# A change to a kernel

A Trainium2 kernel in Tile. Each change is traced through the code before it is run; then its result is given, and at the end why.

## The inputs

From the reference program:

~~~python
D_MODEL = 1024
BATCH = 1
SEQ = 256
DEPTH = 1
N_HEADS = 8
QK_NOPE_DIM = 64
QK_ROPE_DIM = 32
V_HEAD_DIM = 64
Q_LORA_RANK = 256
KV_LORA_RANK = 256
ROPE_THETA = 10000.0
ATTN_WIDTH = N_HEADS * V_HEAD_DIM
Q_BLOCK = 128
FOURIER_GROUPS = 8
FOURIER_GROUP_DIM = 64
FOURIER_WIDTH = FOURIER_GROUPS * FOURIER_GROUP_DIM
N_BRANCHES = 2
N_EXPERT_GROUPS = 4
EXPERTS_PER_GROUP = 8
N_EXPERTS = N_EXPERT_GROUPS * EXPERTS_PER_GROUP
TOP_K_INNER = 2
D_EXPERT = 256
N_ADA = 6
EPS = 1e-6
IN_SIZES = (Q_LORA_RANK, KV_LORA_RANK, QK_ROPE_DIM, FOURIER_WIDTH, N_BRANCHES * D_MODEL)
IN_SPLITS = tuple(int(v) for v in np.cumsum(IN_SIZES)[:-1])
IN_COLS = int(sum(IN_SIZES))
DEPTH_2 = 2
GRID_W = 64
CTX_LEN = 256
HEAD_DIM = 64
NA_HEADS = D_MODEL // 2 // HEAD_DIM
NA_WIN_ROWS = 8
NA_WIN_COLS = 16
DIFF_HEAD_DIM = 64
DIFF_V_DIM = 2 * DIFF_HEAD_DIM
DIFF_HEADS = D_MODEL // 2 // DIFF_V_DIM
NA_WIDTH = NA_HEADS * HEAD_DIM
DIFF_QK_WIDTH = DIFF_HEADS * 2 * DIFF_HEAD_DIM
N_MOD = 9
def setup_inputs(seed=0):
    out = dict(first_inputs(seed))
    for name, value in second_inputs(seed + 1).items():
        if name != "x":
            out[name + "_2"] = value
    return out
def setup_inputs(seed=0):
    import zlib
    import numpy as np
    out = dict(_drawn_inputs(seed))
    spreads = {}
    factors = {'g_norm_mix': 8.0,
     'g_q_lat': 8.0,
     'g_kv_lat': 8.0,
     'b_gates': 8.0,
     'g_norm_ffn': 2.821,
     'b_router_group': 6.133,
     'b_router_expert': 8.0,
     'na_rpb_2': 6.134}
    for name, (base, spread) in spreads.items():
        noise = np.random.default_rng([zlib.crc32(name.encode()), seed]).standard_normal(out[name].shape)
        drawn = base * np.exp(spread * noise) if base else spread * noise
        out[name] = __import__('jax').numpy.asarray(drawn.astype(out[name].dtype))
    for name, factor in factors.items():
        out[name] = (out[name] * factor).astype(out[name].dtype)
    return out
~~~

## The kernel

This version passes the check below. Parts that the changes do not touch are left out, as marked.

~~~python
import math
from contextlib import ExitStack, contextmanager, nullcontext
import numpy as np
import concourse.bass as bass
import concourse.tile as tile
from concourse import mybir
F32 = mybir.dt.float32
F32R = mybir.dt.float32r
I32 = mybir.dt.int32
ALU = mybir.AluOpType
AF = mybir.ActivationFunctionType
AX = mybir.AxisListType
# ... lines 13 to 20 left out
def shape_constants():
# ... lines 22 to 35 left out
    slot = 128.0 * np.arange(16)[None, :] + np.arange(128)[:, None]
# ... lines 37 to 48 left out
    c["K_iota"] = np.broadcast_to(np.arange(256), (128, 256)).astype(f).copy()
# ... lines 50 to 56 left out
SMALL = (("b_sh1", "b_sc1"), ("g_mix",), ("g_q",), ("g_kv",), [f"g2_{i}{j}" for i in range(2) for j in range(3)], ("subln",),
         [f"conv{j}" for j in range(3)])
# ... lines 59 to 63 left out
class Pool:
    def __init__(self, p, bufs):
        self.p, self.bufs = p, bufs
    def tile(self, shape, dt, tag=None, name=None, bufs=1):
        tag = tag or name
        return self.p.tile(list(shape), dt, tag=tag, name=name or tag, bufs=self.bufs.get(tag, bufs))
class Turns:
    def __init__(self, *pools):
        self.n = {}
        self.use(*pools)
    def use(self, *pools):
        self.pools = [(p[0], p[2:]) for p in pools for _ in range(p[1])]
    def tile(self, shape, dt, tag):
        i = self.n.get(tag, 0)
        self.n[tag] = i + 1
        p, own = self.pools[i % len(self.pools)]
        return p.tile(shape, dt, tag=own[0] if own else tag)
class Joined:
    def __init__(self, *parts):
        self.parts = parts
    def __getitem__(self, idx):
        a, c = idx
        j = c.start // 256
        return self.parts[j][a, slice(c.start - 256 * j, c.stop - 256 * j)]
class Background:
    def __init__(self):
        self.q, self.done, self.frac, self.hold = [], set(), 0.0, 0
        self.ctx = nullcontext
    def add(self, name, gen):
        self.q.append((name, gen))
    def step(self, n=1.0):
        if self.hold:
            self.hold -= 1
            return
        self.frac += n
        while self.frac >= 1 and self.q:
# ... lines 100 to 102 left out
    def one(self):
        name, gen = self.q[0]
        try:
            with self.ctx():
                next(gen)
        except StopIteration:
            self.q.pop(0)
            self.done.add(name)
    def need(self, *names):
        while not all(n in self.done for n in names):
            self.one()
def body(tc, A, out, dbg=None, stop=None):
    nc = tc.nc
    V, S, P, PE = nc.vector, nc.scalar, nc.gpsimd, nc.tensor
# ... lines 117 to 121 left out
    def pool(stack, name, bufs=None, **k):
        return Pool(stack.enter_context(tc.tile_pool(name=name, bufs=1, **k)), bufs or {})
    cst = pool(es, "cst")
    xp = pool(es, "xp", dict(x=2))
    rawp = pool(es, "raw", dict(raw=RAW))
    bcp = pool(es, "bc", dict(bc=2))
    sm = pool(es, "sm", {})
    xhp = pool(es, "xh", dict(xh=2))
    psp = pool(es, "ps", dict(mm=4, fl=2, tr=2), space=bass.MemoryType.PSUM)
    drp = pool(es, "dr", {}, space=bass.MemoryType.DRAM)
    accp = pool(es, "acc", dict(acc=2))
    e0 = es.enter_context(ExitStack())
    c0p = pool(e0, "c0")
    nmm = [0, 6]
    def pmm(shape=(128, 512), dt=F32):
        nmm[0] = (nmm[0] + 1) % nmm[1]
        return psp.tile(shape, dt, tag="mm" if nmm[0] < 4 else "fl")
    def pfl(shape=(128, 512), dt=F32):
        return psp.tile(shape, dt, tag="fl")
    def ptr(shape=(128, 512), dt=F32):
        return psp.tile(shape, dt, tag="tr")
    def half(h):
        return slice(512 * h, 512 * h + 512)
    def tok(t):
        return slice(128 * t, 128 * t + 128)
# ... lines 147 to 149 left out
    for i in range(3):
        S.activation(cact[:, i, :], cc[:, i, :], AF.Silu)
    cs1 = c0p.tile([128, 8, 32], F32, name="cs1")
    cs2 = c0p.tile([128, 8, 32], F32, name="cs2")
    for t_, cols in ((cs1, [0]), (cs2, [1, 2])):
        V.memset(t_, 0.0)
        for i, ci in enumerate(cols):
# ... lines 157 to 176 left out
    where = {}
# ... lines 178 to 182 left out
    colv = cst.tile([128, ncol], F32, name="colv")
    def gcol(name):
        c0, n = where[name]
        return colv[:, c0:c0 + n]
    bg, fl = Background(), Background()
    rows = {}
    def gemv_pe(w2d, c0, st):
        ps = pmm()
        wv = w2d.rearrange("(p j) n -> p j n", j=8)
        for j in range(8):
            raw = rawp.tile([128, 1024], F32, tag="raw")
# ... lines 194 to 205 left out
        for pg in gemv_pe(w2d, c0, cs1 if n == 1 else cs2):
# ... lines 207 to 217 left out
    def gemv(w2d, c0, b1d, cidx, early):
        accs = []
        for _ in cidx:
            acc = accp.tile([128, 1024], F32, tag="acc")
# ... lines 222 to 225 left out
        for j in range(8):
            raw = (rawp if early else mrawp).tile([128, 1024], F32, tag="raw")
# ... lines 228 to 231 left out
    def section(name, w2d, c0, b1d, cidx, early=False):
        for accs in gemv(w2d, c0, b1d, cidx, early):
            yield
        for i, acc in enumerate(accs):
# ... lines 236 to 238 left out
            for h in range(2):
                hi = sm.tile([128, 512], F32R, tag="rhi")
                lo = sm.tile([128, 512], F32R, tag="rlo")
                S.copy(hi, acc[:, half(h)])
                V.tensor_tensor(lo, acc[:, half(h)], hi.bitcast(F32), op=ALU.subtract)
                ps = ptr((1, 512))
                PE.matmul(ps, one_r, hi, start=True, stop=False)
                PE.matmul(ps, one_r, lo, start=False, stop=True)
                S.copy(rs[:, half(h)], ps)
            P.dma_start(row, rs)
    def want(name, *a, pe=False, **k):
        bg.add(name, (section_pe if pe else section)(name, *a, **k))
# ... lines 251 to 254 left out
    def ab(nsh, nsc, i, g, tag):
        st = sm.tile([16, 128], F32, name="abst", bufs=2)
        nc.sync.dma_start(st[0:8], rows[nsh, i].rearrange("o (k p) -> (o k) p", p=128))
        nc.sync.dma_start(st[8:16], rows[nsc, i].rearrange("o (k p) -> (o k) p", p=128))
        ps = ptr((128, 16))
        PE.transpose(ps, st, ident[:16, :16])
        r = sm.tile([128, 2, 8], F32, name=tag, bufs=2)
        V.scalar_tensor_tensor(r[:, 0, :], ps[:, 8:16], 1.0, g, op0=ALU.add, op1=ALU.mult)
        V.tensor_copy(r[:, 1, :], ps[:, 0:8])
        return r
    def rsqrt(v, n):
        z = sm.tile([128, n], F32, name=f"rs_z{n}", bufs=3)
        w = sm.tile([128, n], F32, name=f"rs_w{n}", bufs=3)
        vs = [v]
        for i in range(2):
            q = sm.tile([128, n], F32, name=f"rs_q{i}{n}", bufs=3)
            vs.append(q)
        V.tensor_scalar(z.bitcast(I32), v.bitcast(I32), 1, None, op0=ALU.arith_shift_right)
        V.tensor_scalar(z.bitcast(I32), z.bitcast(I32), -1, 0x5f3759df, op0=ALU.mult, op1=ALU.add)
        for i in range(2):
            V.tensor_scalar(vs[i + 1], v, 0.25 ** (i + 1), None, op0=ALU.mult)
        for q in vs:
# ... lines 277 to 283 left out
    def rms(xt, perm=False):
        xh = xhp.tile([128, 1024], F32, tag="xh")
        r = rms_r(xt, xh)
        if perm:
            V.tensor_scalar(xh.rearrange("t (j p) -> t j p", j=8), xt.rearrange("t (p j) -> t j p", j=8), r, -0.125, op0=ALU.mult, op1=ALU.mult)
        else:
            for h in range(2):
                V.tensor_scalar(xh[:, half(h)], xt[:, half(h)], r, -0.125, op0=ALU.mult, op1=ALU.mult)
        return xh
    def rms_r(xt, tmp):
        ss = sm.tile([128, 2], F32, name="ss", bufs=3)
        for h in range(2):
            S.activation(tmp[:, half(h)], xt[:, half(h)], AF.Square, scale=1.0 / 32, accum_out=ss[:, h:h + 1])
# ... lines 297 to 299 left out
    def tr4(src, k0, nk=4, alloc=ptr):
        ps = alloc((128, nk, 128))
        for k in range(nk):
            PE.transpose(ps[:, k, :], src[:, 128 * (k0 + k):128 * (k0 + k) + 128], ident)
        return ps
    def affine(i, dst, src, a, b):
        if i % 2:
            return V.tensor_scalar(dst, src, a, b, op0=ALU.mult, op1=ALU.add)
        return S.activation(dst, src, AF.Identity, scale=a, bias=b)
    def split(src, hi, lo):
        S.copy(hi, src)
        return V.tensor_tensor(lo, src, hi.bitcast(F32), op=ALU.subtract)
    def xpair(w, ntok, tag="xT"):
# ... lines 313 to 328 stand in the diff
        return w2d[128 * k0:128 * (k0 + nk), c0:c0 + n].rearrange("(k p) n -> p k n", p=128)
    def wtile(w, w2d, k0, nk, c0, n, rawp=rawp):
        ws = w2d if isinstance(w2d, tuple) else (w2d,)
        step = 1024 // (n * len(ws)) or 1
        res = []
        for k in range(0, nk, step):
            m = min(step, nk - k)
            raw = rawp.tile([128, m, n * len(ws)], F32, tag="raw")
            for j, src in enumerate(ws):
                nc.sync.dma_start(raw[:, :, n * j:n * j + n], wrows(src, k0 + k, m, c0, n))
            hi = w.tile([128, m, n * len(ws)], F32R, tag="whi")
            lo = w.tile([128, m, n * len(ws)], F32R, tag="wlo")
            split(raw, hi, lo)
            res += [(hi[:, i], lo[:, i]) for i in range(m)]
        return res
    def mm3(ps, xh, xl, wh, wl, start, stop):
        PE.matmul(ps, xh, wh, start=start, stop=False)
        PE.matmul(ps, xh, wl, start=False, stop=False)
        PE.matmul(ps, xl, wh, start=False, stop=stop)
    @contextmanager
    def after(*ops):
        with ExitStack() as st_:
            for op in ops:
                st_.enter_context(tc.issue_after(op.ins))
            yield
    def tick(rate):
        bg.step(rate)
        fl.step(FLD)
    def proj(w, xT, w2d, c0, n, groups, rate=0.0, pre=None, blocks=None, ws=None):
        blocks = blocks or list(range(0, len(xT), 4))
        last = blocks[-1] + 3
        res = {}
        ws = ws or {}
        for g, tts in enumerate(groups):
            for t in tts:
                res[t] = pmm((128, n))
            for kb in blocks:
                if g == 0:
                    tick(rate)
                    if kb not in ws:
                        ws[kb] = wtile(w, w2d, kb, 4, c0, n)
                for i in range(4):
                    for t in tts:
                        xh, xl = xT[kb + i]
                        mm3(res[t], xh[:, tok(t)], xl[:, tok(t)], *ws[kb][i], kb + i == blocks[0], kb + i == last and pre is None)
# ... lines 374 to 379 stand in the diff
        if s is None:
            V.tensor_tensor(tm, ps, gate[:, cs_], op=ALU.mult)
        else:
            V.scalar_tensor_tensor(tm, ps, s, gate[:, cs_], op0=ALU.mult, op1=ALU.mult)
        V.tensor_tensor(xt[:, cs_], xt[:, cs_], tm, op=ALU.add)
    w_ada, b_ada, w_fin, b_fin = A["w_ada"][0], A["b_ada"][0], A["w_ada_final"], A["b_ada_final"]
    mw, mb = A["mod_w_2"], A["mod_b_2"]
    x = [xp.tile([128, 1024], F32, tag="x") for _ in range(2)]
    ab1 = cst.tile([128, 2, 8], F32, name="ab1")
    bm = sm.tile([128, 8], F32, name="bm")
    for s_ in (1, 0):
        for ps in gemv_pe(w_ada, 1024 * s_, cs1):
            pass
        cp = sm.tile([128, 512], F32, tag=("rlo", "rhi")[s_])
        S.copy(cp, ps)
        if s_:
# ... lines 396 to 401 left out
            ps = ptr((128, ncol))
            PE.transpose(ps, stag, ident[:ncol, :ncol])
            V.tensor_copy(colv, ps)
            tri_r = c0p.tile([128, 128], F32R, tag="stag")
            V.tensor_copy(tri_r, tri)
            V.scalar_tensor_tensor(bm, gcol("b_sc1"), 1.0, gcol("g_mix"), op0=ALU.add, op1=ALU.mult)
        pk = ptr((128, 4, 2))
        for k in range(4):
            PE.matmul(pk[:, k, :], cp[:, tok(k)], sel[:, :, 0], start=True, stop=True)
        ps = pk.rearrange("p k h -> p h k")
        dst = ab1[:, 1 - s_, :].rearrange("p (h k) -> p h k", h=2)
        if s_:
            V.tensor_tensor(dst, ps, gcol("g_mix").rearrange("p (h k) -> p h k", h=2), op=ALU.mult)
            V.tensor_tensor(ab1[:, 0, :], ab1[:, 0, :], bm, op=ALU.add)
        else:
            V.tensor_tensor(dst, ps, gcol("b_sh1").rearrange("p (h k) -> p h k", h=2), op=ALU.add)
    srcs = {"a": (w_ada, b_ada, [0]), "f": (w_fin, b_fin, [0]), "m": (mw[0], mb[0], [1, 2])}
    for n, src, s_, on_pe in FIRST:
        w_, b_, ci = srcs[src]
        want(n, w_, 1024 * s_, b_, ci, **{"pe" if on_pe else "early": True})
    for i in range(2):
        for s_ in range(0 if i else 3, 9):
            want(f"m{i}_{s_}", mw[i], 1024 * s_, mb[i], [1, 2] if i == 0 and s_ < 5 else [1])
    e1 = es.enter_context(ExitStack())
    w = pool(e1, "w1", dict(whi=4, wlo=4, xTh=2, xTl=2, zn=2, qk=2, pr=2, pT=3, acc=1))
    w_in = A["w_in"][0]
    ws = {kb: wtile(w, w_in, kb, 4, 0, 512) for kb in (0, 4)}
    uT = norm_T(w, x, ab1, pmm)
# ... lines 430 to 434 left out
    split(brow, bh, bl)
# ... lines 436 to 446 left out
    parts = []
    rest = 2 * math.pi
    for _ in range(3):
        e = math.floor(math.log2(rest)) - 7
        q = math.floor(rest / 2.0 ** e) * 2.0 ** e
        parts.append(q)
        rest -= q
    parts.append(float(np.float32(rest)))
    MAGIC = 12582912.0
    for i, shift in enumerate([math.pi / 2, 0.0]):
# ... lines 457 to 459 left out
        V.tensor_scalar(kk, kk, MAGIC, None, op0=ALU.add)
# ... lines 461 to 476 left out
        V.tensor_tensor(ta, x1, cb, op=ALU.mult)
        V.tensor_tensor(tb, x2, sb, op=ALU.mult)
        V.tensor_tensor(td, x2, cb, op=ALU.mult)
        V.tensor_tensor(te, x1, sb, op=ALU.mult)
        V.tensor_tensor(dst[:, :, :, 0:16], ta, tb, op=ALU.subtract)
        V.tensor_tensor(dst[:, :, :, 16:32], td, te, op=ALU.add)
    bg.hold = 2
# ... lines 484 to 497 left out
    V.tensor_scalar(ss, ss, EPS, None, op0=ALU.add)
# ... lines 499 to 503 left out
    znT = accp.tile([128, 4, 256], F32, tag="acc")
    c0 = where["g_q"][0]
    for t in range(2):
        ps = tr4(zn[t], 0)
# ... lines 508 to 526 left out
        ps = pmm()
# ... lines 528 to 530 left out
        ps = pmm()
# ... lines 532 to 537 left out
    fin = [xhp.tile([128, 512], F32, tag="xh") for _ in range(2)]
    for t in range(2):
        S.copy(fin[t], psf[t])
    cs = accp.tile([128, 2, 512], F32, tag="acc")
# ... lines 542 to 544 left out
        ps = pmm()
# ... lines 546 to 556 left out
    def gate_chunk(g):
# ... lines 558 to 560 left out
        pss = proj(w, uT, w_in, 1056 + 512 * g, 512, [[0, 1]], R1, pre)
# ... lines 562 to 565 left out
    for hp in range(4):
        pTs = []
        for h in (2 * hp, 2 * hp + 1):
# ... lines 569 to 578 left out
            bg.step(BGH)
# ... lines 580 to 584 left out
            for t in range(2):
                ex = S.activation(pr[:, t, :], ps[:, t, :], AF.Exp, scale=scale, bias=nm[:, t:t + 1], accum_out=sums[:, t:t + 1])
# ... lines 587 to 589 left out
            pp = ptr((128, 2, 256))
# ... lines 591 to 594 left out
            if h % 2:
                S.copy(pT, pp)
# ... lines 597 to 599 left out
        po = pmm((128, 256))
# ... lines 601 to 605 left out
        split(po, *pair)
# ... lines 607 to 609 left out
    for h in range(2):
        for t in range(2):
            gh = gates[t].rearrange("p (b n) -> p b n", b=2)[:, :, half(h)]
            with tc.issue_after(ex.ins):
                S.activation(gh, gh, AF.Sigmoid)
# ... lines 615 to 621 left out
    bg.need("sh2", "sc2")
# ... lines 623 to 628 left out
    V.scalar_tensor_tensor(A2, A2, 1.0, g2, op0=ALU.add, op1=ALU.mult)
    mrg = [w.tile([128, 1024], F32, tag="qk"[t] + "f") for t in range(2)]
    mT = xpair(w, 256)
    for h in range(2):
        pa = proj(w, aT, A["w_branch_attn"][0], 512 * h, 512, [[0, 1]], R1)
        pf = proj(w, fT, A["w_branch_fourier"][0], 512 * h, 512, [[0, 1]], R1)
        for t in range(2):
            tm = w.tile([128, 512], F32, tag="pr")
            V.tensor_tensor(mrg[t][:, half(h)], pa[t], gates[t][:, 512 * h:512 * h + 512], op=ALU.mult)
            V.tensor_tensor(tm, pf[t], gates[t][:, 1024 + 512 * h:1536 + 512 * h], op=ALU.mult)
            V.tensor_tensor(mrg[t][:, half(h)], mrg[t][:, half(h)], tm, op=ALU.add)
            ps = tr4(mrg[t], 4 * h)
            split(ps, mT[h][0][:, :, tok(t)], mT[h][1][:, :, tok(t)])
    bg.need("gt1")
    gt1 = bcrow("gt1")
    mT = percol(mT)
    for h in range(2):
        po = proj(w, mT, A["w_out"][0], 512 * h, 512, [[0], [1]] if h else [[0, 1]], R1)
        for t in range(2):
            resid(w, x[t], half(h), po[t], gt1)
    bg.need("m0_0", "m0_1")
    mdc = ab("m0_0", "m0_1", 1, gcol("g2_00"), "md1")
    e1.close()
    if stop == "h1":
        dbg2("h", x)
        return es.close()
    ff = pool(es, "ff", dict(whi=FFB, wlo=FFB, xTh=2, xTl=2), side="right")
    xcp = pool(es, "xc", dict(xc=2), side="right")
    e2 = es.enter_context(ExitStack())
    w = pool(e2, "w2", dict(raw=EW, Sg=2, yh=YB, yl=YB, XG=XGN, csg=3))
    nmm[1] = 4
    ering = Turns((rawp, RAW), (w, EW), (accp, 2, "acc"))
    xc = [xcp.tile([128, 1024], F32, tag="xc") for _ in range(2)]
    tT = [w.tile([128, 4, 256], F32, tag="raw") for _ in range(2)]
    tT_d = drp.tile([128, 8, 256], F32, name="tT_d")
    xq = [(w.tile([128, 1024], F32R, name=f"xqh{t}"), w.tile([128, 1024], F32R, name=f"xql{t}")) for t in range(2)]
    slotid = w.tile([128, 16], F32, name="slotid")
    nc.sync.dma_start(slotid, A["K_misc"][:, 512 + NROW + 4:])
    xhs, affs = [], []
    for t in range(2):
        xh = rms(x[t], perm=True)
        for b in range(2):
            ps = tr4(xh, 4 * b)
# ... lines 672 to 674 left out
        xhs.append(xh)
    for t in range(2):
        nc.sync.dma_start(xc[t], A["ctx_2"][0, tok(t), :])
    def st(shape, name):
        return w.tile(shape, F32, name=name)
# ... lines 680 to 690 left out
        V.tensor_reduce(mx, v, axis=AX.X, op=ALU.max)
        V.tensor_tensor(oh, v, bro(mx, n), op=ALU.is_equal)
        V.tensor_tensor(oh, oh, rowc(desc, n), op=ALU.mult)
        mi = st([128, 2], name + "i")
        V.tensor_reduce(mi, oh, axis=AX.X, op=ALU.max)
        V.tensor_tensor(oh, oh, bro(mi, n), op=ALU.is_equal)
# ... lines 697 to 712 left out
    ps = ptr((128, 3, 32))
# ... lines 714 to 722 left out
    V.tensor_tensor(dsl, dsl, ovf, op=ALU.add)
# ... lines 724 to 730 left out
    with after(*affs):
        for t in range(2):
            split(xhs[t], *xq[t])
    def router_rest():
        dia = w.tile([128, 4, 128], F32, tag="csg")
        V.tensor_tensor(dia, ident.rearrange("p (o n) -> p o n", o=1).to_broadcast([128, 4, 128]),
                        dd.rearrange("p (a o) -> p a o", o=1).to_broadcast([128, 4, 128]), op=ALU.mult)
        pd = pmm()
        PE.matmul(pd, ones, dia.rearrange("p a n -> p (a n)"), start=True, stop=True)
        S.copy(drow, pd.rearrange("p (i n) -> p i n", i=2))
# ... lines 741 to 743 left out
        V.tensor_tensor(e2_, m2, m1, op=ALU.subtract)
# ... lines 745 to 747 left out
        V.tensor_reduce(den, gex, axis=AX.X, op=ALU.add)
# ... lines 749 to 773 left out
        V.tensor_scalar(tmp, a0, s1, None, op0=ALU.is_equal)
        return V.scalar_tensor_tensor(dst, a1, s2, tmp, op0=ALU.is_equal, op1=ALU.add)
    def load_gu(e_gate, e_up, b):
        raw = ering.tile([128, 2, 2, 256], F32, tag="raw")
# ... lines 778 to 780 left out
    def load_dn(e_down, s_):
        raw = ering.tile([128, 1024], F32, tag="raw")
        nc.sync.dma_start(raw, e_down.rearrange("(p s) n -> p s n", s=2)[:, s_])
        return raw
    def hidden(pg, wcol, pre="", bufs=2):
        sg = w.tile([128, 256], F32, tag=pre + "sg", bufs=bufs)
        S.activation(sg, pg[:, 0:256], AF.Silu)
        hh = w.tile([128, 2, 128], F32, tag=pre + "hh", bufs=bufs)
# ... lines 789 to 791 left out
    def hidden_T(hh, pre="", bufs=2):
        ps = ptr((128, 2, 128))
        for s_ in range(2):
            PE.transpose(ps[:, s_, :], hh[:, s_, :], ident)
        hT = w.tile([128, 2, 128], F32, tag=pre + "hT", bufs=bufs)
        V.tensor_copy(hT, ps)
        return hT
    def gather(g):
        for t in range(2):
            tmp = w.tile([128, 256], F32, tag="oh2")
            Sg = w.tile([128, 256], F32R, tag="Sg")
            last = onehot(Sg, tmp, iota, iota, ddg[:, t, g:g + 1], ddg[:, 2 + t, g:g + 1])
# ... lines 804 to 817 left out
        ps = ptr((128, 2, 2))
# ... lines 819 to 827 left out
    def overflow():
        most = nc.values_load(cnt_i[0:1, 0:1], min_val=0, max_val=T)
        with tc.If(most > CAP):
# ... lines 831 to 841 left out
            with tc.For_i(0, NE, 1) as e:
# ... lines 843 to 850 left out
                gu = [s_[ed].rearrange("o (p j) n -> p (o j) n", j=8) for s_ in (wg_, wu_)]
                dn_ = wd_[ed].rearrange("o (p s) n -> p (o s) n", s=2)
                for t in range(2):
                    pg = ptr()
                    for k in range(8):
# ... lines 856 to 860 left out
                        PE.matmul(pg.rearrange("p (g n) -> p g n", g=2), ot, ow, start=k == 0, stop=k == 7)
                    hT = hidden_T(hidden(pg, we[:, t:t + 1], "o_", 1), "o_", 1)
                    for h in range(2):
                        py = ptr()
                        for f in range(2):
                            ow = w.tile([128, 512], F32, tag="o_w", bufs=2)
                            nc.sync.dma_start(ow, dn_[:, f, half(h)])
                            PE.matmul(py, hT[:, f, :], ow, start=f == 0, stop=f == 1)
                        resid(w, x[t], half(h), py, gt2, tag="o_w")
    hid = drp.tile([128, 22, 256], F32, name="hid")
    def ctx_up():
        wg, wu = A["ffn_w_gate_2"][0, 0], A["ffn_w_up_2"][0, 0]
        for fc in range(0, 22, 2):
            pss = []
            for src in (wg, wu):
                ps = pfl((128, 2, 256))
                ws = wtile(ff, src, 0, 8, 128 * fc, 256, ering)
                for s_ in range(2):
                    for k, (wh, wl) in enumerate(ws):
                        xh, xl = cT[k]
                        PE.matmul(ps[:, s_, :], wh[:, tok(s_)], xh, start=k == 0, stop=False)
                        PE.matmul(ps[:, s_, :], wh[:, tok(s_)], xl, start=False, stop=False)
                        PE.matmul(ps[:, s_, :], wl[:, tok(s_)], xh, start=False, stop=k == 7)
                pss.append(ps)
                if src is wg:
                    sg = w.tile([128, 2, 256], F32, tag="csg")
                    S.activation(sg, ps, AF.Silu)
                    yield
            V.tensor_tensor(sg, pss[1], sg, op=ALU.mult)
            P.dma_start(hid[:, fc:fc + 2, :], sg)
            yield
    hhs = []
    def expert_down(p):
        wdn = [[load_dn(wd_[e], s_) for e in (2 * p, 2 * p + 1)] for s_ in range(2)]
        hT = hidden_T(hhs[p])
# ... lines 896 to 899 left out
        for h in range(2):
            py = pmm()
            for f in range(2):
                for i in range(2):
                    sl = slice(64 * i, 64 * i + 64)
                    PE.matmul(py[sl, :], hT[:, f, sl], wdn[f][i][:, half(h)], start=f == 0, stop=f == 1)
            ys.append([w.tile([128, 512], F32R, tag=tag) for tag in ("yh", "yl")])
            split(py, *ys[h])
        for h in range(2):
            for t in range(2):
                ps = pmm()
                for i in range(2):
                    PE.matmul(ps, ST[:, tok(t)], ys[h][i], start=i == 0, stop=i == 1)
                resid(w, x[t], half(h), ps, gt2, tag="csg")
    Ss, XGs = [[] for _ in range(8)], [[] for _ in range(8)]
    for g in range(8):
        ins = gather(g)
        if g == 0:
            with after(ins[0]):
                router_rest()
                cT = norm_T(ff, xc, mdc)
            fl.add("up", ctx_up())
        slot_weights(g)
        XG = XGs[g]
        for pl in range(2):
            p = 2 * g + pl
            if p == PIF:
                overflow()
                ering.use((rawp, RAW), (w, EW), (accp, 2, "acc"), (xhp, 2, "xh"))
            if p == 14:
                ering.use((rawp, RAW), (w, EW))
            if p == 10:
                bg.need("scf", "shf")
                ering.use((rawp, RAW), (w, EW), (xhp, 2, "xh"))
                scb, shb = (accp.tile([128, 1024], F32, tag="acc") for _ in range(2))
                gfb = ering.tile([128, 1024], F32, tag="raw")
                for dst, src in ((scb, rows["scf", 0]), (shb, rows["shf", 0]), (gfb, A["g_norm_final"].rearrange("(o n) -> o n", o=1))):
                    nc.sync.dma_start(dst, src.to_broadcast([128, 1024]))
                V.scalar_tensor_tensor(scb, scb, 1.0, gfb, op0=ALU.add, op1=ALU.mult)
                V.tensor_scalar(scb, scb, -0.125, None, op0=ALU.mult)
                mdx = ab("m0_0", "m0_1", 0, gcol("g2_00"), "md0")
            es_ = (2 * p, 2 * p + 1)
            wgu = [[load_gu(wg_[e], wu_[e], b) for e in es_] for b in range(4)]
            pg = pmm()
            for k in range(8):
                for i in range(2):
                    sl = slice(64 * i, 64 * i + 64)
                    PE.matmul(pg[sl, :].rearrange("p (g n) -> p g n", g=2), XG[k][:, 128 * pl + 64 * i:128 * pl + 64 * i + 64],
                              wgu[k // 2][i][:, :, k % 2, :], start=k == 0, stop=k == 7)
            hhs.append(hidden(pg, wslot[:, p:p + 1]))
            fl.step(FLR)
            if p >= LAG:
                expert_down(p - LAG)
            fl.step(FLR)
            if "shf" not in bg.done:
                bg.step(BGE)
    for p in range(16 - LAG, 16):
        expert_down(p)
        fl.step(FLR)
    fl.need("up")
    def final_norm():
        for t in range(2):
            xh = xhp.tile([128, 1024], F32, tag="xh")
            r = rms_r(x[t], xh)
            for h in range(2):
                V.scalar_tensor_tensor(xh[:, half(h)], x[t][:, half(h)], r, scb[:, half(h)], op0=ALU.mult, op1=ALU.mult)
                V.tensor_tensor(x[t][:, half(h)], xh[:, half(h)], shb[:, half(h)], op=ALU.add)
    def ctx_down():
        for h in range(2):
            ps = [pfl() for _ in range(2)]
            for f in range(0, 22, 2):
                hr = rawp.tile([128, 2, 256], F32, tag="raw")
                nc.sync.dma_start(hr, hid[:, f:f + 2, :])
                hi, lo = (w.tile([128, 2, 256], F32R, tag="csg") for _ in range(2))
                split(hr, hi, lo)
                for k, (wh, wl) in enumerate(wtile(wp, A["ffn_w_down_2"][0, 0], f, 2, 512 * h, 512)):
                    for t in range(2):
                        mm3(ps[t], hi[:, k, tok(t)], lo[:, k, tok(t)], wh, wl, f + k == 0, f + k == 21)
                yield
            if h == 0:
                bg.need("m0_2")
# ... lines 981 to 994 stand in the diff
                for t in range(2):
                    V.tensor_tensor(hs[t], pu[t], hs[t], op=ALU.mult)
            else:
                pgu = [pmm() for _ in range(2)]
                for kb in (0, 4):
                    tick(rate)
                    for k, (wh, wl) in enumerate(wtile(wp, (wg, wu), kb, 4, 128 * fc, 256)):
                        xh, xl = xT[kb + k]
                        for t in range(2):
                            mm3(pgu[t], xh[:, tok(t)], xl[:, tok(t)], wh, wl, kb + k == 0, kb + k == 7)
                for t in range(2):
                    S.activation(hs[t][:, 0:256], pgu[t][:, 0:256], AF.Silu)
                    V.tensor_tensor(hs[t][:, 0:256], pgu[t][:, 256:512], hs[t][:, 0:256], op=ALU.mult)
            for s2 in range(0, nf, 2):
                pt = ptr((128, 2, 256))
# ... lines 1010 to 1063 stand in the diff
    fl.add("down", ctx_down())
    for _ in range(FL0):
        fl.one()
# ... lines 1067 to 1079 stand in the diff
    lv = mrawp.tile([128, 4, 64], F32, tag="raw")
    nc.sync.dma_start(lv.rearrange("p a d -> p (a d)"), A["diff_lambda_2"].rearrange("o a d -> o (a d)").to_broadcast([128, 256]))
    lp = w.tile([128, 2, 64], F32, name="lp")
    V.tensor_tensor(lp, lv[:, 0:4:2, :], lv[:, 1:4:2, :], op=ALU.mult)
    ls = w.tile([128, 2], F32, name="ls")
    V.tensor_reduce(ls, lp, axis=AX.X, op=ALU.add)
    S.activation(ls, ls, AF.Exp)
# ... lines 1087 to 1090 left out
    V.tensor_scalar(subg, gcol("subln"), 1.0 - lam_init, None, op0=ALU.mult)
    rt = w.tile([128, 2, 2, 32], F32, name="rt2")
    nc.sync.dma_start(rt, A["K_rope2"].rearrange("(t p) i f -> p t i f", p=128))
    colout = w.tile([128, 64], I32, name="colout")
    nc.sync.dma_start(colout, A["K_colout"])
    flip = w.tile([128, 128], F32, name="flip")
# ... lines 1097 to 1110 stand in the diff
                continue
            tk = xhp.tile([128, 512], F32, tag="xh")
            if n[1] == "b" and t < 2:
                x1, x2 = (ps.rearrange("p (h f two) -> p h f two", two=2, f=32)[:, :, :, i] for i in range(2))
                d1, d2 = (tk.rearrange("p (h f two) -> p h f two", two=2, f=32)[:, :, :, i] for i in range(2))
                cb, sb = (rt[:, t, i:i + 1, :].to_broadcast([128, 8, 32]) for i in range(2))
# ... lines 1117 to 1122 left out
            else:
                S.copy(tk, ps)
            pt = tr4(tk, 0)
            V.tensor_copy((qT if n[0] == "q" else kT)[n][:, :, tok(t)], pt)
    qkv("kb", 2048)
    qkv("qb", 1536)
# ... lines 1129 to 1132 left out
    for h in range(4):
        pT = xcp.tile([128, 4, 256], F32, tag="xc")
        for t in range(2):
            prs, rs = [], []
            for m in range(2):
                ps = pmm()
                ms = slice(64 * m, 64 * m + 64)
                PE.matmul(ps, qT["qb"][ms, h, tok(t)], kT["kb"][ms, h, :], start=True, stop=True)
# ... lines 1141 to 1145 left out
                S.activation(pr, ps, AF.Exp, scale=0.125, bias=nm, accum_out=su)
# ... lines 1147 to 1152 left out
            S.copy(pT[:, :, tok(t)], tr4(prs[0], 0))
        po = pmm((128, 2, 128))
# ... lines 1155 to 1157 left out
        for t in range(2):
            S.activation(dn[t][:, tok(h)], po[:, t, :], AF.Square, scale=128.0 ** -0.5, accum_out=ss8[:, 4 * t + h:4 * t + h + 1])
# ... lines 1160 to 1163 left out
    mT = xpair(w, 256)
    V.tensor_scalar(ss8, ss8, EPS, None, op0=ALU.add)
    r8 = rsqrt(ss8, 8)
    for t in range(2):
        for h in range(4):
            V.tensor_scalar(dn[t][:, tok(h)], dn[t][:, tok(h)], r8[:, 4 * t + h:4 * t + h + 1], -0.125, op0=ALU.mult, op1=ALU.mult)
        ps = tr4(dn[t], 0)
        u = ff.tile([128, 4, 128], F32, tag="u", bufs=2)
        V.tensor_scalar(u, ps, subg, None, op0=ALU.mult)
        split(u, mT[1][0][:, :, tok(t)], mT[1][1][:, :, tok(t)])
    rpb = A["na_rpb_2"]
    for hp in range(4):
        pTs = [xcp.tile([128, 4, 256], F32, tag="xc") for _ in range(2)]
# ... lines 1177 to 1187 left out
        for t in range(2):
            for i in range(2):
                ps = pmm()
                ms = slice(64 * i, 64 * i + 64)
                j0 = 2 - 2 * t
                PE.matmul(ps, qT["qa"][ms, hp, tok(t)], kT["ka"][ms, hp, :], start=True, stop=False)
# ... lines 1194 to 1199 left out
                S.activation(pr, ps, AF.Exp, scale=0.125, bias=nm, accum_out=su)
                V.reciprocal(su, su)
                V.tensor_scalar(pr, pr, su, None, op0=ALU.mult)
                S.copy(pTs[i][:, :, tok(t)], tr4(pr, 0))
        po = pmm((128, 256))
        for c in range(4):
            for i in range(2):
                h = 2 * hp + i
                PE.matmul(po[64 * i:64 * i + 64, :], vv["va"][c][:, 64 * h:64 * h + 64], pTs[i][:, c, :], start=c == 0, stop=c == 3)
        split(po, mT[0][0][:, hp, :], mT[0][1][:, hp, :])
# ... lines 1210 to 1271 stand in the diff
    V.tensor_scalar(fgb, fgb, -0.125, None, op0=ALU.mult)
    for t in range(2):
        xh = xhp.tile([128, 1024], F32, tag="xh")
        r = rms_r(x[t], xh)
# ... lines 1276 to 1281 stand in the diff
BGH = 1.5
# ... lines 1283 to 1289 stand in the diff
        'w_branch_attn', 'w_branch_fourier', 'b_gates', 'w_out', 'g_norm_ffn', 'w_router_group', 'b_router_group',
        'w_router_expert', 'b_router_expert', 'w_expert_gate', 'w_expert_up', 'w_expert_down', 'w_ada_final',
        'b_ada_final', 'g_norm_final', 'c_2', 'ctx_2', 'c_ctx_2', 'mod_w_2', 'mod_b_2', 'norm_g_2', 'ffn_w_gate_2',
        'ffn_w_up_2', 'ffn_w_down_2', 'attn_w_in_2', 'attn_w_out_2', 'na_rpb_2', 'diff_lambda_2', 'diff_subln_g_2',
        'conv_w_in_2', 'conv_w_out_2', 'conv_w_2', 'final_g_2']
_OUTS = [((1, 256, 1024), 'float32')]
def kernel(**inputs):
    import concourse.bacc as _bacc
    import concourse.tile as _tile
    from concourse.bass_utils import run_bass_kernel_spmd as _run
    nc = _bacc.Bacc("TRN2", target_bir_lowering=False, num_devices=1)
    arrays, A = {}, {}
# ... lines 1302 to 1304 left out
    for name, a in given.items():
        arrays[f"in_{name}_dram"] = a
        A[name] = nc.dram_tensor(f"in_{name}_dram", a.shape, mybir.dt.from_np(a.dtype), kind="ExternalInput").ap()
    shape, dtype = _OUTS[0]
    out = nc.dram_tensor("out_0_dram", shape, mybir.dt.from_np(np.dtype(dtype)), kind="ExternalOutput").ap()
# ... lines 1310 to 1313 left out
~~~

## The check

Each version is built for the chip and then run in the instruction-level simulator with its race detector on. The run must end, and the outputs must be finite and agree with the reference within bounds. A version can fail by a data race, a semaphore race, a deadlock, NaN or inf, wrong values, a read of memory that it has not written, or a refusal by the build. The simulator fills memory that was never written with NaN and refuses most reads of bytes that still belong to an earlier tile. Tile gives a tile its slot at its first write; tiles of one tag take their slots in the order in which the code first writes them, while other ready work may be reordered; a deadlock over slots is found when the kernel is built.

## Change 1, to the kernel above

~~~diff
--- before.py
+++ after.py
@@ -313,16 +313,26 @@
         return [(w.tile([128, 4, ntok], F32R, tag=tag + "h"), w.tile([128, 4, ntok], F32R, tag=tag + "l")) for _ in range(2)]
     def percol(pairs):
         return [(hi[:, k, :], lo[:, k, :]) for hi, lo in pairs for k in range(4)]
-    def norm_T(w, xx, mod, alloc=ptr, wu=None):
-        pairs = xpair(w, 256)
+    def norm_steps(pairs, w, xx, mod, alloc=ptr):
         for t in range(2):
             xh = rms(xx[t])
             for b in range(2):
+                yield
                 ps = tr4(xh, 4 * b, alloc=alloc)
-                u = (wu or w).tile([128, 4, 128], F32, tag="u", bufs=2)
+                u = w.tile([128, 4, 128], F32, tag="u", bufs=2)
                 for k in range(4):
                     affine(k, u[:, k, :], ps[:, k, :], mod[:, 0, 4 * b + k:4 * b + k + 1], mod[:, 1, 4 * b + k:4 * b + k + 1])
                 last = split(u, pairs[b][0][:, :, tok(t)], pairs[b][1][:, :, tok(t)])
+        return last
+    def norm_T(w, xx, mod, alloc=ptr, wx=None):
+        pairs = xpair(wx or w, 256)
+        steps = norm_steps(pairs, w, xx, mod, alloc)
+        while True:
+            try:
+                next(steps)
+            except StopIteration as end:
+                last = end.value
+                break
         bg.ctx = lambda: tc.issue_after(last.ins)
         return percol(pairs)
     def wrows(w2d, k0, nk, c0, n):
@@ -374,6 +384,24 @@
             if pre is not None:
                 for t in tts:
                     pre(res[t])
+        return res
+    def proj_turns(w, xT, parts, n, tail, rate=0.0, blocks=(0, 4)):
+        res = [[pmm((128, n)) for _ in parts] for t in range(2)]
+        items = [(kb, j) for kb in blocks for j in range(len(parts))]
+        if blocks[-1] == blocks[0] + 4 and tail == len(items):
+            items = [(kb, j) for j in range(len(parts)) for kb in blocks]
+        ws = {}
+        def block(kb, j, tts):
+            for i in range(4):
+                for t in tts:
+                    xh, xl = xT[kb + i]
+                    mm3(res[t][j], xh[:, tok(t)], xl[:, tok(t)], *ws[kb, j][i], kb == blocks[0] and i == 0, kb == blocks[-1] and i == 3)
+        for n_, (kb, j) in enumerate(items):
+            tick(rate)
+            ws[kb, j] = wtile(w, parts[j][0], kb, 4, parts[j][1], n)
+            block(kb, j, (0, 1) if n_ < len(items) - tail else (0,))
+        for kb, j in items[len(items) - tail:]:
+            block(kb, j, (1,))
         return res
     def resid(w, xt, cs_, ps, gate, s=None, tag="pr", bufs=2):
         tm = w.tile([128, 512], F32, tag=tag, bufs=bufs)
@@ -981,14 +1009,19 @@
                 gate = bcrow("m0_2", 1)
             for t in range(2):
                 resid(w, xc[t], half(h), ps[t], gate, 0.5)
-    def ffn(i, f, xT, gate, rate):
+    def ffn(i, f, xT, gate, rate, between=None):
         wg, wu, wd = A["ffn_w_gate_2"][i, f], A["ffn_w_up_2"][i, f], A["ffn_w_down_2"][i, f]
         hT = []
         for fc in range(0, 22, 4):
             nf = min(4, 22 - fc)
             hs = [w.tile([128, 512], F32, tag="sg", bufs=3) for _ in range(2)]
-            if nf == 4:
-                pg = proj(wp, xT, wg, 128 * fc, 512, [[0, 1]] if fc else [[0], [1]], rate)
+            if fc == 0:
+                res = proj_turns(wp, xT, [(wg, 0), (wu, 0)], 512, 4, rate)
+                for t in range(2):
+                    S.activation(hs[t], res[t][0], AF.Silu)
+                    V.tensor_tensor(hs[t], res[t][1], hs[t], op=ALU.mult)
+            elif nf == 4:
+                pg = proj(wp, xT, wg, 128 * fc, 512, [[0, 1]], rate)
                 for t in range(2):
                     S.activation(hs[t], pg[t], AF.Silu)
                 pu = proj(wp, xT, wu, 128 * fc, 512, [[0, 1]], rate)
@@ -1010,54 +1043,46 @@
                 for t in range(2):
                     for s_ in range(2):
                         PE.transpose(pt[:, s_, tok(t)], hs[t][:, tok(s2 + s_)], ident)
-                hi = w.tile([128, 2, 256], F32R, tag="hTh")
-                lo = w.tile([128, 2, 256], F32R, tag="hTl")
+                hi, lo = htile(2)
                 split(pt, hi, lo)
                 hT += [(hi[:, s_], lo[:, s_]) for s_ in range(2)]
-        if callable(gate):
-            gate = gate()
+        if between:
+            between()
+        gate = gate()
         ps = [[pmm() for _ in range(2)] for _ in range(2)]
         ws = []
+        def down(t, h, k):
+            mm3(ps[t][h], hT[k][0][:, tok(t)], hT[k][1][:, tok(t)], ws[k][0][:, half(h)], ws[k][1][:, half(h)], k == 0, k == 22 - 1)
         tail = 22 - 2 * TAIL
         for kb in range(0, 22, 2):
             if kb < tail:
                 tick(rate)
             ws += wtile(wp, wd, kb, 2, 0, 1024)
             if kb < tail:
-                order = [(t, kb + k) for k in range(2) for t in range(2)]
-            elif kb == 22 - 2:
-                order = [(t, k) for t in range(2) for k in range(tail, 22)]
-            else:
-                continue
-            for t, k in order:
-                hh, hl = hT[k]
-                for h in range(2):
-                    mm3(ps[t][h], hh[:, tok(t)], hl[:, tok(t)], ws[k][0][:, half(h)], ws[k][1][:, half(h)], k == 0, k == 22 - 1)
+                for k in range(kb, kb + 2):
+                    for t in range(2):
+                        for h in range(2):
+                            down(t, h, k)
         for t in range(2):
             for h in range(2):
+                for k in range(tail, 22):
+                    down(t, h, k)
                 resid(w, x[t], half(h), ps[t][h], gate, 0.5)
     e3 = es.enter_context(ExitStack())
-    def lat_ffn(i, f, s0, g, rate, first=None):
-        nonlocal w, wp
+    def htile(n, F=F32R):
+        return [w.tile([128, 2, 256], F, tag="hT" + "hl"[i % 2]) for i in range(n)]
+    def lat_ffn(i, f, s0, g, rate, first=None, between=None):
         names = [f"m{i}_{s0 + j}" for j in range(3)]
-        bg.need(*names[0:2])
-        md = first[0] if first else ab(*names[0:2], 0, gcol(g), "md0")
         def gate():
             bg.need(names[2])
             return bcrow(names[2])
-        if not first:
-            gt = gate()
-            xT = norm_T(ff, x, md)
-            bg.hold = 4
+        if first:
+            xT = first
         else:
-            xT, gt = first[1], gate
-        w = pool(e3, f"wf{i}{f}", dict(whi=4 - FFB, wlo=4 - FFB, hTh=11, hTl=11, csg=2))
-        wp = Turns((ff, FFB), (w, 4 - FFB))
-        ffn(i, f, xT, gt, rate)
-        if first:
-            fl.need("down")
-            nmm[1] = 6
-        e3.close()
+            bg.need(*names[0:2])
+            xT = norm_T(ff, x, ab(*names[0:2], 0, gcol(g), "md0"))
+            bg.hold = HOLD
+        ffn(i, f, xT, gate, rate, between)
     final_norm()
     xT = norm_T(ff, x, mdx)
     wp = Turns((ff, FFB))
@@ -1067,13 +1092,24 @@
     e2.close()
     e0.close()
     mrawp = pool(es, "mraw", dict(raw=3))
-    lat_ffn(0, 0, 0, "g2_00", BG2, (mdx, xT))
+    w = pool(e3, "wf00", dict(whi=4 - FFB, wlo=4 - FFB, hTh=11, hTl=11, csg=2))
+    wp = Turns((ff, FFB), (w, 4 - FFB))
+    md = cT = None
+    def ctx_norm():
+        nonlocal md, cT
+        bg.need("m0_3", "m0_4")
+        md = [ab("m0_3", "m0_4", j, gcol("g2_01"), f"md{j}") for j in range(2)]
+        pairs = xpair(ff, 256)
+        yield from norm_steps(pairs, ff, xc, md[1])
+        cT = percol(pairs)
+    lat_ffn(0, 0, 0, "g2_00", BG2, xT, lambda: fl.add("ctx", ctx_norm()))
+    fl.need("ctx")
+    nmm[1] = 6
+    e3.close()
     if stop == "f00":
         dbg2("x", x); dbg2("xc", xc)
         return es.close()
-    bg.need("m0_3", "m0_4")
-    md = [ab("m0_3", "m0_4", j, gcol("g2_01"), f"md{j}") for j in range(2)]
-    bg.hold = 4
+    bg.hold = HOLD
     w = pool(e3, "w4", dict(whi=AWB - FFB, wlo=AWB - FFB, xTh=2, xTl=2, pr=3, va=4, vb=4))
     wp = Turns((ff, FFB), (w, AWB - FFB))
     lam_init = 0.8 - 0.6 * math.exp(0.0)
@@ -1097,14 +1133,13 @@
     nc.sync.dma_start(flip, A["K_flip"])
     neg = w.tile([128, 64], F32, name="neg")
     P.memset(neg, -8e30)
-    cT = norm_T(w, xc, md[1], wu=ff)
-    xT = [tuple(Joined(*p_) for p_ in zip(*pairs)) for pairs in zip(norm_T(ff, x, md[0]), cT)]
+    xT = [tuple(Joined(*p_) for p_ in zip(*pairs)) for pairs in zip(norm_T(ff, x, md[0], wx=w), cT)]
     qT = {n: w.tile([128, 4, 256], F32, name=n) for n in ("qa", "qb")}
     kT = {n: w.tile([128, 4, 512], F32, name=n) for n in ("ka", "kb")}
     vv = {n: [w.tile([128, 512], F32, tag=n) for _ in range(4)] for n in ("va", "vb")}
     w_ai = A["attn_w_in_2"][0]
     def qkv(n, c0):
-        pss = proj(wp, xT, w_ai, c0, 512, [[0, 1]] if n[0] == "q" else [[0, 1], [2, 3]], BG3)
+        pss = proj(wp, xT, w_ai, c0, 512, [[0, 1]] if n[0] == "q" else [[2, 3], [0, 1]], BG3)
         for t, ps in pss.items():
             if n[0] == "v":
                 S.copy(vv[n][t], ps)
@@ -1210,62 +1245,62 @@
     mT = percol(mT)
     bg.need("m0_5")
     gt = bcrow("m0_5")
-    for h in range(2):
-        pss = proj(wp, mT, A["attn_w_out_2"][0], 512 * h, 512, [[0], [1]] if h else [[0, 1]], BG3, blocks=[4, 0])
-        for t in range(2):
-            resid(w, x[t], half(h), pss[t], gt)
+    wp.use((ff, FFB), (w, AWB - FFB), (w, 1, "xTh"), (w, 1, "xTl"))
+    res = proj_turns(wp, mT, [(A["attn_w_out_2"][0], 512 * h) for h in range(2)], 512, ATAIL, BG3, (4, 0))
+    for t in range(2):
+        for h in range(2):
+            resid(w, x[t], half(h), res[t][h], gt)
     e3.close()
     if stop == "attn":
         dbg2("x", x)
         return es.close()
+    w = pool(e3, "wf", dict(whi=4 - FFB, wlo=4 - FFB, hTh=11, hTl=11, sg=4))
+    wp = Turns((ff, FFB), (w, 4 - FFB), (xcp, 1, "xc"))
     lat_ffn(0, 1, 6, "g2_02", BG4)
     lat_ffn(1, 0, 0, "g2_10", BG4)
     bg.need("m1_3", "m1_4")
     md = ab("m1_3", "m1_4", 0, gcol("g2_11"), "md0")
-    bg.hold = 4
-    w = pool(e3, "w5", dict(whi=4 - FFB, wlo=4 - FFB))
-    wp = Turns((ff, FFB), (w, 4 - FFB))
     xT = norm_T(ff, x, md)
+    bg.hold = HOLD
     w_ci = A["conv_w_in_2"][0]
-    uT = w.tile([128, 8, 258], F32, name="uT")
-    P.memset(uT[:, :, 0:1], 0.0)
-    P.memset(uT[:, :, 257:258], 0.0)
-    vT = w.tile([128, 8, 256], F32, name="vT")
+    vT = []
     for h in range(2):
-        uk = [w.tile([128, 512], F32, tag="uk", bufs=4) for t in range(2)]
-        pc = proj(wp, xT, w_ci, 1024 + 512 * h, 512, [[0, 1]], 1.0)
-        for t in range(2):
-            S.copy(uk[t], pc[t])
-        ph = proj(wp, xT, w_ci, 2048 + 512 * h, 512, [[0, 1]], 1.0)
-        for t in range(2):
-            V.tensor_tensor(uk[t], ph[t], uk[t], op=ALU.mult)
-            S.copy(uT[:, 4 * h:4 * h + 4, 1 + 128 * t:129 + 128 * t], tr4(uk[t], 0))
-        for k in range(4 * h, 4 * h + 4):
-            for j in range(3):
-                c0 = where[f"conv{j}"][0] + k
-                cw = colv[:, c0:c0 + 1]
-                if j == 0:
-                    V.tensor_scalar(vT[:, k, :], uT[:, k, 0:256], cw, None, op0=ALU.mult)
-                else:
-                    V.scalar_tensor_tensor(vT[:, k, :], uT[:, k, j:j + 256], cw, vT[:, k, :], op0=ALU.mult, op1=ALU.add)
-    mT2 = xpair(w, 256, "m")
+        uk = [w.tile([128, 512], F32, tag="sg", bufs=3) for t in range(2)]
+        parts = [(w_ci, 1024 + 512 * h), (w_ci, 2048 + 512 * h)]
+        res = proj_turns(wp, xT, parts, 512, 0 if h else 4, BG5)
+        us, vs = htile(2, F32), htile(2, F32)
+        for t in range(2):
+            S.copy(uk[t], res[t][0])
+            V.tensor_tensor(uk[t], res[t][1], uk[t], op=ALU.mult)
+            pt = tr4(uk[t], 0)
+            for i in range(2):
+                S.copy(us[i][:, :, tok(t)], pt[:, 2 * i:2 * i + 2, :])
+        for k in range(4):
+            u, v = us[k // 2][:, k % 2, :], vs[k // 2][:, k % 2, :]
+            cw = [gcol(f"conv{j}")[:, 4 * h + k:4 * h + k + 1] for j in range(3)]
+            V.tensor_scalar(v, u, cw[1], None, op0=ALU.mult)
+            V.scalar_tensor_tensor(v[:, 1:256], u[:, 0:255], cw[0], v[:, 1:256], op0=ALU.mult, op1=ALU.add)
+            V.scalar_tensor_tensor(v[:, 0:255], u[:, 1:256], cw[2], v[:, 0:255], op0=ALU.mult, op1=ALU.add)
+        vT += vs
+    mT2 = []
     for h in range(2):
-        pb = proj(wp, xT, w_ci, 512 * h, 512, [[0, 1]], 1.0)
-        for t in range(2):
-            bgt = w.tile([128, 512], F32, tag="uk", bufs=4)
+        pb = proj(wp, xT, w_ci, 512 * h, 512, [[0, 1]], BG5)
+        ms = [htile(2) for _ in range(2)]
+        for t in range(2):
+            bgt = w.tile([128, 512], F32, tag="sg", bufs=3)
             S.copy(bgt, pb[t])
             ps = tr4(bgt, 0)
             u = ff.tile([128, 4, 128], F32, tag="u", bufs=2)
-            V.tensor_tensor(u, ps, vT[:, 4 * h:4 * h + 4, tok(t)], op=ALU.mult)
-            split(u, mT2[h][0][:, :, tok(t)], mT2[h][1][:, :, tok(t)])
+            for i in range(2):
+                V.tensor_tensor(u[:, 2 * i:2 * i + 2, :], ps[:, 2 * i:2 * i + 2, :], vT[2 * h + i][:, :, tok(t)], op=ALU.mult)
+                split(u[:, 2 * i:2 * i + 2, :], *(m[:, :, tok(t)] for m in ms[i]))
+        mT2 += [(hi[:, s_], lo[:, s_]) for hi, lo in ms for s_ in range(2)]
     bg.need("m1_5")
     gt = bcrow("m1_5")
-    mT2 = percol(mT2)
-    for h in range(2):
-        pss = proj(wp, mT2, A["conv_w_out_2"][0], 512 * h, 512, [[0], [1]] if h else [[0, 1]], 1.0)
-        for t in range(2):
-            resid(w, x[t], half(h), pss[t], gt)
-    e3.close()
+    res = proj_turns(wp, mT2, [(A["conv_w_out_2"][0], 512 * h) for h in range(2)], 512, CTAIL, BG5)
+    for t in range(2):
+        for h in range(2):
+            resid(w, x[t], half(h), res[t][h], gt)
     lat_ffn(1, 1, 6, "g2_12", BG4)
     fgb = mrawp.tile([128, 1024], F32, tag="raw")
     nc.sync.dma_start(fgb, A["final_g_2"].rearrange("(o n) -> o n", o=1).to_broadcast([128, 1024]))
@@ -1276,6 +1311,7 @@
         for h in range(2):
             V.scalar_tensor_tensor(xh[:, half(h)], x[t][:, half(h)], r, fgb[:, half(h)], op0=ALU.mult, op1=ALU.mult)
             nc.sync.dma_start(out[0, tok(t), half(h)], xh[:, half(h)])
+    e3.close()
     es.close()
 RAW, EW, AWB, FFB, YB = 8, 4, 3, 2, 2
 LAG = 1
@@ -1283,7 +1319,9 @@
 FLR, BGE, FLD, FL0 = 0.6, 1.0, 0.8, 3
 BG1, BG2, BG3, BG4 = 1.5, 1.0, 1.2, 0.8
 PIF = 2
-TAIL = 2
+TAIL, ATAIL, CTAIL = 4, 3, 4
+HOLD = 4
+BG5 = 1.0
 XGN = 9
 FIRST = (("gt1", "a", 2, 1), ("sh2", "a", 3, 1), ("sc2", "a", 4, 1), ("m0_0", "m", 0, 1), ("m0_1", "m", 1, 1), ("gt2", "a", 5, 0), ("m0_2", "m", 2, 1), ("scf", "f", 1, 1), ("shf", "f", 0, 1))
 _INS = ['x', 'c', 'positions', 'w_ada', 'b_ada', 'g_norm_mix', 'w_in', 'g_q_lat', 'g_kv_lat', 'w_uq', 'w_uk', 'w_uv',
~~~

### Trace

1. The hunks in order.
 - `norm_T` is split into a generator `norm_steps` plus a driver. The `u` tile now comes from `w`, the pairs from `wx or w`, tags `xTh`/`xTl`.
 - `proj_turns` is new: up to four `pmm` banks, `wtile` tiles (tags `raw`, `whi`, `wlo`), and a `tail` of items whose t=1 half is issued last.
 - `ffn`: `fc == 0` uses `proj_turns(..., 512, 4, rate)`. `hi, lo` come from `htile`. The down projection gets a `down` helper and a longer tail (`TAIL` 2 to 4).
 - `lat_ffn` no longer opens a pool. `wf00` is opened outside, and `ctx_norm` joins the `fl` queue through `between`.
 - Attention: `cT` is made earlier in `ff`, the latent pairs in `w`, groups `[[2, 3], [0, 1]]`; the output projection uses `proj_turns` with blocks `(4, 0)`, tail 3.
 - One pool `wf` serves the rest. The convolution is rewritten on `htile` tiles with shifted slices. Constants `ATAIL, CTAIL, HOLD, BG5` appear.

2. `norm_steps`. Does the value returned reach `last`? `return last` ends the generator, and `except StopIteration as end: last = end.value` collects it; for `ctx_norm`, `yield from` discards it. `yield` stands after `xh = rms(...)`, so xh is written before the pause and transposed after it. Each xh is a fresh `xh` tile and Tile orders its reuse. This closes.

3. `ctx_norm` buffers. `xpair(ff, 256)` takes the two `xTh` and two `xTl` slots of `ff`, which hold the xT of the first ffn. It is queued by `between()`, after the last gate and up matmuls on xT, so the release of that xT does not depend on later code. It is queued behind "down", so xc has its `resid` writes issued before `rms(xx[t])`. `fl.need("ctx")` precedes the read of `cT`. This closes.

4. The down tail. With TAIL 4, `tail = 14`, so k = 14..21 are eight `whi` tiles over `wp = Turns((ff, FFB), (w, 4 - FFB))`, which is 2 + 2 = 4 slots. Does the fifth tile wait for ever?
 Tile 1 (k=14) is read by `down(0,0,14)` through `down(1,1,14)`. All four `ps[t][h]` were first written at kb=0, so none of those matmuls needs a new PSUM slot. `down(1,1,14..17)` needs only weights already present, so it is ready work that may run ahead of `down(0,0,18)`. The slots free up and the loop drains. Over-subscription alone is not a fault.

5. `proj_turns` at `fc == 0` of the first ffn: parts `[(wg,0),(wu,0)]`, blocks (0,4), tail 4. `items` starts as (0,0),(0,1),(4,0),(4,1), length 4. `blocks[-1] == blocks[0] + 4` is 4 == 4 and `tail == len(items)` is 4 == 4, so the list becomes (0,0),(4,0),(0,1),(4,1): all of gate, then all of up.
 `n_ < len(items) - tail` is `n_ < 0`, so each item first runs with t = 0 only; the t = 1 blocks follow for all four.

6. Weight tiles there. In `wtile`, n = 512 gives `step = 1024 // 512 = 2`, so nk = 4 makes two `whi` and two `wlo` tiles per item, eight of each over the call. The slots are four, as in step 4.
 - (0,0): W1, W2. (4,0): W3, W4. (0,1): W5, W6. (4,1): W7, W8.
 Without other users, W5 falls on index 4 % 4 = 0, the pool `ff`, behind W1. W1 is released when both `block(0,0,(0,))` and the late `block(0,0,(1,))` have read it.

7. PSUM tiles there. `nmm[1] = 4` was set when e2 opened, and `nmm[1] = 6` comes only after this `lat_ffn`, so every `pmm` has `tag="mm" if nmm[0] < 4`, that is `mm`, four slots. First writes in code order:
 - `block(0,0,(0,))` writes res[0][0];
 - `block(0,1,(0,))` writes res[0][1];
 - then in the tail `block(0,0,(1,))` writes res[1][0];
 - `block(0,1,(1,))` writes res[1][1].
 Tiles of one tag are first written in that order, free bank or not.

8. Can the scheduler run `block(0,0,(1,))` early, as step 4 allowed? Its weights and xT are ready, but its first matmul (`start=True`, kb = 0, i = 0) is the first write of res[1][0], which must follow the first write of res[0][1]. That one is `block(0,1,(0,))`, whose weight is W5. W5's `split` needs W1's slot. W1 is freed only by `block(0,0,(1,))`.
 The ring is: W5 waits for W1's release, that for res[1][0]'s first write, that for res[0][1]'s first write, that for W5. No edge depends on timing.

9. Could `ctx_down`, stepped by `tick(rate)`, break the ring? It draws two `whi` tiles per step from the same `wp`, so it adds claimants on the same four slots and never frees W1..W4. With its pairs interleaved, an earlier W (W3 on W1's slot) can be the one that waits, still for a t = 1 read behind res[0][1]. Its matmuls go to `fl` banks. The ring stands.
 In the kb-outer order, W1..W4 would have served (0,0) and (0,1), first-writing both res[0][0] and res[0][1] before any fifth tile. The reordering line is what creates the ring. The old `[[0], [1]]` projection first wrote res[0] with its first weight tile, so its res[1] was never stuck.

10. The other calls. Attention out: blocks (4, 0) give 0 == 8, so there is no reordering; items (4,0),(4,1),(0,0),(0,1), tail 3. Item (4,0) runs with t = 0, 1; (4,1) with t = 0 first-writes res[0][1] from the second weight pair, after which res[1][1] is free to start. No ring there. Convolution-in at h = 0 and conv-out with `CTAIL` 4 take the reordered branch too, with five slots and `mm`/`fl` mixed. They come later in the build.

11. The convolution arithmetic. v[0:256] = u·cw1; v[1:256] += u[0:255]·cw0; v[0:255] += u[1:256]·cw2. The old padded form used uT[k, j:j+256] with u at column 1, which gives the same taps and zero edges. The in-place accumulate names the same slice for input and output. This closes.

12. Weighing. Values, norms and the longer down tail close. The ring in step 8 holds on every schedule at the first gate/up block of the first latent ffn, and the slot cycle is found when the kernel is built, ahead of any simulated access. The forecast is a deadlock over the `whi`/`wlo` slots and the `mm` order.

Verdict before the run: it deadlocks (chance of passing: 8 in 100).

### Result

The version deadlocked.

~~~text
DeadlockException: Deadlock detected!
Tile raw_11016 (needed by I-11017, InstDMACopy from kernel.py::228) is waiting for a slot of tag 'raw' (without tag= or offset=, a tile's tag is its name) of pool 'mraw' (bufs=3); all of that tag's slots are held by raw_10835, raw_10914, raw_10953.
Tile whi_10456 (needed by I-10458, InstTensorCopy from kernel.py::310) is waiting for a slot of tag 'whi' (without tag= or offset=, a tile's tag is its name) of pool 'ff' (bufs=2); all of that tag's slots are held by whi_10366, whi_10399.
Tile raw_10692 (needed by I-10693, InstDMACopy from kernel.py::348) is waiting for a slot of tag 'raw' (without tag= or offset=, a tile's tag is its name) of pool 'raw' (bufs=8); all of that tag's slots are held by raw_10358, raw_10427, raw_10433, raw_10454, raw_10460, raw_10662, raw_10668, raw_10686.
Tile xTh_10429 (needed by I-10431, InstTensorCopy from kernel.py::310) is waiting for a slot of tag 'xTh' (without tag= or offset=, a tile's tag is its name) of pool 'w4' (bufs=2); all of that tag's slots are held by xTh_9937, xTh_9939.
Tile xTl_10360 (needed by I-10362, InstTensorCopy from kernel.py::310) is waiting for a slot of tag 'xTl' (without tag= or offset=, a tile's tag is its name) of pool 'w4' (bufs=2); all of that tag's slots are held by xTl_9938, xTl_9940.
Tile acc_11887 (needed by I-11888, InstMemset from kernel.py::222) is waiting for a slot of tag 'acc' (without tag= or offset=, a tile's tag is its name) of pool 'acc' (bufs=2); all of that tag's slots are held by acc_10832, acc_11394.
If the tiles on a line above must be live at the same time, raise bufs= for their tag or give some of them another tag.
  line 1348, in kernel: with _tile.TileContext(nc) as tc:
~~~

## Trying a fix

The `xTh`/`xTl` lines name pool `w4`. `xTh_9937`, `xTl_9938`, `xTh_9939` and `xTl_9940` are numbered as one `xpair(w, 256)` call makes its tiles, here `mT`, the operand of the attention output projection. The new `wp.use` line sends weight tiles to the same tags of `w`. Six `qkv` projections (two likely in left-out lines) drew 24 weight tiles, so the next turn is 24 % 5 = 4: the first weight, `xTl_10360`, needs an `xTl` slot. Its slot frees only after the projection's matmuls on `mT`, which need that weight. `xTh_10429` waits likewise; `whi_10456` and the raw tiles queue behind. A repair can give these turns slots outside the live `mT`. Pool `ff` has two of each, last used by `cT`, whose readers are the earlier projections.

~~~diff
--- before.py
+++ after.py
@@ -1246,5 +1246,5 @@
     bg.need("m0_5")
     gt = bcrow("m0_5")
-    wp.use((ff, FFB), (w, AWB - FFB), (w, 1, "xTh"), (w, 1, "xTl"))
+    wp.use((ff, FFB), (w, AWB - FFB), (ff, 1, "xTh"), (ff, 1, "xTl"))
     res = proj_turns(wp, mT, [(A["attn_w_out_2"][0], 512 * h) for h in range(2)], 512, ATAIL, BG3, (4, 0))
     for t in range(2):
~~~

Each borrowed turn takes hi and lo from one tag, exactly the two `ff` slots, and a 2 by 512 weight tile has the 4 by 256 size of `cT`, so no space is added. The last three items hold six weight tiles over five turns; the eighth waits for the third, whose t = 1 matmuls need only present weights and an open bank. The remaining risk is a later fault hidden so far, in the convolution's reordered `proj_turns` or its shared `wf` slots. Chance of passing: 80 in 100.

The patched version passed the check.

The run confirms that moving the two borrowed turns to `ff` removes the deadlock, though no chip ran it. The patch cures the fault for the check and keeps five turns. It gives up some freedom: the next `norm_T(ff, ...)` reuses slots the borrowed weights held. "(two likely in left-out lines)" is false: only `qkv("kb", 2048)` and `qkv("qb", 1536)` are printed, so the other four were guessed at, and the 24 tiles rest on them.

## Why change 1 failed

The rule is the code's own: a tile's slot is held until its last reader, so a weight may not wait for a slot whose last reader itself waits for that weight, directly or through other tiles. Here the holders are `mT`, the operand of the projection's matmuls. Before the change the output projection drew its weights only from the `whi` and `wlo` slots of `ff` and `w`, apart from `mT`.

On a chip. The build stops while the instructions are being ordered, so no program exists and nothing reaches a chip.

The trace in hindsight. Right outcome, wrong cause. The trace never examined the `wp.use` line. Step 10 is false where it says "No ring there" of attention out. Steps 8, 9 and 12 are false: "The ring is", "The ring stands" and "holds on every schedule". No waiter names pool `wf00`, and the patched version keeps that first `proj_turns` call unchanged, yet passes. Which edge of step 8 is missing the printed lines do not show. Step 9 also miscounts: `ctx_down` calls `wtile` with nk = 2 and n = 512, so step = 2 and it draws one `whi` tile and one `wlo` tile per step, not two `whi` tiles. The pass also settles the down tail of step 4 and the convolution of steps 10 and 11.

To carry over. When a weight ring is extended with borrowed tags, list the tiles holding those tags' slots at that point, and check that no last reader of those tiles waits, directly or through other tiles, for a borrowed weight.
